# A change to a kernel

A Trainium2 kernel in Tile. Each change is traced through the code before it is run; then its result is given, and at the end why.

## The inputs

From the reference program:

~~~python
D_MODEL = 2048
BATCH = 1
SEQ = 256
DEPTH = 1
MEM_LEN = 256
EPS = 1e-6
NEG_INF = -1e30
D_FF = 5632
MIX_WIDTH = D_MODEL
GLA_WIDTH = MIX_WIDTH // 2
MOBA_WIDTH = MIX_WIDTH - GLA_WIDTH
GLA_HEADS = 4
GLA_DV = GLA_WIDTH // GLA_HEADS
GLA_DK = GLA_DV // 2
GLA_QK = GLA_HEADS * GLA_DK
GLA_GATE_RANK = 16
GLA_GATE_TAU = 16.0
GLA_CHUNK = 64
MOBA_DH = 128
MOBA_HEADS = MOBA_WIDTH // MOBA_DH
MOBA_BLOCK = 256
MOBA_TOPK = 3
MOBA_QCHUNK = 32
XATTN_HEADS = 4
XATTN_DH = 128
XATTN_WIDTH = XATTN_HEADS * XATTN_DH
IN_SPLITS = (GLA_QK, GLA_QK, GLA_WIDTH, GLA_WIDTH, GLA_GATE_RANK, MOBA_WIDTH, MOBA_WIDTH, MOBA_WIDTH)
W_IN_COLS = sum(IN_SPLITS)
kernel_name = "hymba_gla_moba_macaron_layer"
_drawn_inputs = setup_inputs
def setup_inputs(seed: int = 0) -> dict:
    key = jax.random.key(seed)
    ks = jax.random.split(key, 32)
    L = DEPTH
    def w(k, shape, fan_in):
        return jax.random.normal(k, shape, jnp.float32) * (fan_in ** -0.5)
    def gain(k, shape):
        return 1.0 + 0.05 * jax.random.normal(k, shape, jnp.float32)
    return {
        "x": jax.random.normal(ks[0], (BATCH, SEQ, D_MODEL), jnp.float32),
        "mem": jax.random.normal(ks[1], (BATCH, MEM_LEN, D_MODEL), jnp.float32),
        "ffn1_norm": gain(ks[2], (L, D_MODEL)),
        "ffn1_w_gate": w(ks[3], (L, D_MODEL, D_FF), D_MODEL),
        "ffn1_w_up": w(ks[4], (L, D_MODEL, D_FF), D_MODEL),
        "ffn1_w_down": w(ks[5], (L, D_FF, D_MODEL), D_FF),
        "mix_norm": gain(ks[6], (L, D_MODEL)),
        "w_in": w(ks[7], (L, D_MODEL, W_IN_COLS), D_MODEL),
        "gla_w_gate2": w(ks[8], (L, GLA_GATE_RANK, GLA_QK), GLA_GATE_RANK),
        "gla_b_gate2": 0.1 * jax.random.normal(ks[9], (L, GLA_QK), jnp.float32),
        "gla_out_norm": gain(ks[10], (L, GLA_DV)),
        "moba_q_norm": gain(ks[11], (L, MOBA_DH)),
        "moba_k_norm": gain(ks[12], (L, MOBA_DH)),
        "w_out": w(ks[13], (L, MIX_WIDTH, D_MODEL), MIX_WIDTH),
        "xattn_norm": gain(ks[14], (L, D_MODEL)),
        "mem_norm": gain(ks[15], (L, D_MODEL)),
        "xattn_w_q": w(ks[16], (L, D_MODEL, XATTN_WIDTH), D_MODEL),
        "xattn_w_kv": w(ks[17], (L, D_MODEL, 2 * XATTN_WIDTH), D_MODEL),
        "xattn_w_o": w(ks[18], (L, XATTN_WIDTH, D_MODEL), XATTN_WIDTH),
        "xattn_q_norm": gain(ks[19], (L, XATTN_DH)),
        "xattn_k_norm": gain(ks[20], (L, XATTN_DH)),
        "ffn2_norm": gain(ks[21], (L, D_MODEL)),
        "ffn2_w_gate": w(ks[22], (L, D_MODEL, D_FF), D_MODEL),
        "ffn2_w_up": w(ks[23], (L, D_MODEL, D_FF), D_MODEL),
        "ffn2_w_down": w(ks[24], (L, D_FF, D_MODEL), D_FF),
    }
def setup_inputs(seed=0):
    import zlib
    import numpy as np
    out = dict(_drawn_inputs(seed))
    spreads = {}
    factors = {'gla_b_gate2': 3.53,
     'gla_out_norm': 2.865,
     'moba_q_norm': 8.0,
     'moba_k_norm': 8.0,
     'xattn_norm': 8.0,
     'mem_norm': 8.0,
     'xattn_q_norm': 8.0,
     'xattn_k_norm': 8.0,
     'ffn2_norm': 3.029}
    for name, (base, spread) in spreads.items():
        noise = np.random.default_rng([zlib.crc32(name.encode()), seed]).standard_normal(out[name].shape)
        drawn = base * np.exp(spread * noise) if base else spread * noise
        out[name] = __import__('jax').numpy.asarray(drawn.astype(out[name].dtype))
    for name, factor in factors.items():
        out[name] = (out[name] * factor).astype(out[name].dtype)
    return out
~~~

## The kernel

This version passes the check below.

~~~python
import collections
from contextlib import ExitStack, contextmanager
import concourse.bass as bass
import concourse.tile as tile
from concourse import mybir
from concourse.masks import make_identity
from concourse._compat import with_exitstack
F32 = mybir.dt.float32
F32R = mybir.dt.float32r
BF16 = mybir.dt.bfloat16
AF = mybir.ActivationFunctionType
ALU = mybir.AluOpType
AX = mybir.AxisListType
PSUM = bass.MemoryType.PSUM
P = 128
D = 2048
T = 256
M = 256
NT = T // P
KC = D // P
DFF = 5632
NB = 512
EPS = 1e-6
NEG = -1e30
GH = 4
GDK = 128
GDV = 256
GQK = GH * GDK
GW = GH * GDV
RANK = 16
TAU = 16.0
CH = 64
NCH = T // CH
BH = 8
DH = 128
XH = 4
XW = XH * DH
OFF_Q, OFF_K, OFF_V, OFF_R = 0, GQK, 2 * GQK, 2 * GQK + GW
OFF_LR = OFF_R + GW
OFF_MQ = OFF_LR + RANK
OFF_MK = OFF_MQ + BH * DH
OFF_MV = OFF_MK + BH * DH
RAWS = 3
HIS = 6
T2K = 7
KINDS = "NSNSNSNN"
@with_exitstack
def hymba_layer(ctx: ExitStack, tc: tile.TileContext, x, mem, ffn1_norm, ffn1_w_gate, ffn1_w_up,
                ffn1_w_down, mix_norm, w_in, gla_w_gate2, gla_b_gate2, gla_out_norm, moba_q_norm,
                moba_k_norm, w_out, xattn_norm, mem_norm, xattn_w_q, xattn_w_kv, xattn_w_o,
                xattn_q_norm, xattn_k_norm, ffn2_norm, ffn2_w_gate, ffn2_w_up, ffn2_w_down, out):
    nc = tc.nc
    x, mem, out = x[0], mem[0], out[0]
    w1g, w1u, w1d = ffn1_w_gate[0], ffn1_w_up[0], ffn1_w_down[0]
    w2g, w2u, w2d = ffn2_w_gate[0], ffn2_w_up[0], ffn2_w_down[0]
    w_in, w_out = w_in[0], w_out[0]
    w_q, w_kv, w_o = xattn_w_q[0], xattn_w_kv[0], xattn_w_o[0]
    const = ctx.enter_context(tc.tile_pool(name="const", bufs=1))
    wp = ctx.enter_context(tc.tile_pool(name="wp", bufs=RAWS))
    act = ctx.enter_context(tc.tile_pool(name="act", bufs=1))
    small = ctx.enter_context(tc.tile_pool(name="small", bufs=2))
    pools = {}
    @contextmanager
    def phase(name, n_mm):
        with tc.tile_pool(name=f"mm{name}", bufs=n_mm, space=PSUM) as mm, \
                tc.tile_pool(name=f"aux{name}", bufs=8 - n_mm, space=PSUM) as aux, \
                tc.tile_pool(name=f"tmp{name}", bufs=2) as tmp, \
                tc.tile_pool(name=f"own{name}", bufs=1) as own:
            pools.update(mm=mm, aux=aux, tmp=tmp, own=own)
            yield
    count = [0]
    def nm(s):
        count[0] += 1
        return f"{s}_{count[0]}"
    x_sb = act.tile([P, NT, D], F32, tag="x", name="x_sb")
    norms = [ffn1_norm, mix_norm, xattn_norm, mem_norm, ffn2_norm]
    G1, GMIX, GX, GMEM, G2 = range(5)
    graw = const.tile([P, P], F32, name="graw")
    nc.sync.dma_start(graw[:KC, :], ffn1_norm.rearrange("o (c p) -> (o c) p", p=P))
    for t in range(NT):
        nc.sync.dma_start(x_sb[:, t, :NB], x[t * P:(t + 1) * P, :NB])
    warm = small.tile([P, 48], F32, tag="warm", name="warm", bufs=1)[:, :1]
    nc.vector.memset(warm, 0.0)
    nc.scalar.activation(warm, warm, AF.Silu)
    ident = const.tile([P, P], F32, name="ident")
    make_identity(nc, ident)
    gT1 = const.tile([P, 32], F32, name="gT1")[:, :KC]
    gT2 = const.tile([P, 96], F32, name="gT2")[:, :4 * KC + 4]
    gT = [gT1] + [gT2[:, i * KC:(i + 1) * KC] for i in range(4)]
    g_mq, g_mk, g_xq, g_xk = (gT2[:, 4 * KC + i:4 * KC + i + 1] for i in range(4))
    def turn_gains(src, dst, ps):
        n = src.shape[0]
        nc.tensor.transpose(ps[:, :n], src, ident[:n, :n])
        nc.scalar.activation(dst, ps[:, :n], AF.Copy)
    def aux_tile(shape):
        n = 1
        for s in shape[1:]:
            n *= s
        t = pools["aux"].tile([P, NB], F32, tag="aux", name=nm("aux"))[:, :n]
        if len(shape) == 3:
            t = t.rearrange("p (a b) -> p a b", a=shape[1])
        return t
    def act_tile(shape, tag, dtype=F32):
        return act.tile(shape, dtype, tag=tag, name=nm(tag))
    def own_tile(shape, tag, dtype=F32):
        return pools["own"].tile(shape, dtype, tag=tag, name=nm(tag))
    def tmp_tile(shape, tag, bufs=2, dtype=F32):
        return pools["tmp"].tile(shape, dtype, tag=tag, name=nm(tag), bufs=bufs)
    def half_kb(shape=(P, NB)):
        return tmp_tile(list(shape), "t2k", 8 if "mix" in pools else T2K)
    ahead = {}
    def raw_tile():
        return wp.tile([P, 4, NB], F32, tag="raw", name=nm("raw"))
    def load_raw(k0, c0, w, n=NB, step=4):
        raw = raw_tile()[:, :step, :n]
        nc.sync.dma_start(raw, w[k0 * P:(k0 + step) * P, c0:c0 + n].rearrange("(k p) n -> p k n", p=P))
        return raw
    def take_raw(k0, c0, w, n=NB, step=4):
        key = id(w), k0, c0
        return ahead.pop(key) if key in ahead else load_raw(k0, c0, w, n, step)
    def load_pair(k0, c0, wg, wu):
        raw = raw_tile()
        for dst, w in ((raw[:, 1:3, :], wg), (raw[:, 0:4:3, :], wu)):
            nc.sync.dma_start(dst, w[k0 * P:(k0 + 2) * P, c0:c0 + NB].rearrange("(k p) n -> p k n", p=P))
        return raw
    def split_to(hi, lo, src):
        nc.scalar.activation(hi, src, AF.Copy)
        nc.vector.tensor_tensor(lo, src, hi.bitcast(F32), op=ALU.subtract)
    def split_raw(raw):
        k, n = raw.shape[1:]
        bufs = 3 if "mix" in pools else HIS
        hi, lo = (tmp_tile([P, 2, NB], tag, bufs, F32R)[:, :k, :n] for tag in ("whi", "wlo"))
        split_to(hi, lo, raw)
        return [(hi[:, i, :], lo[:, i, :]) for i in range(k)]
    def mm3(p, a, w, start, stop):
        nc.tensor.matmul(p, a[0], w[0], start=start, stop=False)
        nc.tensor.matmul(p, a[0], w[1], start=False, stop=False)
        nc.tensor.matmul(p, a[1], w[0], start=False, stop=stop)
    def bank(n=NB):
        return pools["mm"].tile([P, NB], F32, tag="mm", name=nm("mm"))[:, :n]
    class Block:
        def __init__(self, a, w, c0, nk, done, w_k0=0, n=NB):
            self.a, self.w, self.c0, self.nk, self.w_k0, self.n = a, w, c0, nk, w_k0, n
            self.done = done
            self.ps = [bank(n) for _ in range(NT)]
        def step(self, k0, nk=4):
            hi, lo = self.a
            k2 = k0
            while k2 < k0 + nk:
                raw = take_raw(self.w_k0 + k2, self.c0, self.w, self.n, min(4, k0 + nk - k2))
                for i in range(0, raw.shape[1], 2):
                    ws = split_raw(raw[:, i:i + 2])
                    for t in range(NT):
                        s = slice(t * P, (t + 1) * P)
                        for k, w in enumerate(ws, k2 + i):
                            mm3(self.ps[t], (hi[:, k, s], lo[:, k, s]), w, k == 0,
                                k == self.nk - 1)
                k2 += raw.shape[1]
            pump()
            if k0 + nk == self.nk:
                self.done(self.ps)
    class Pair:
        def __init__(self, a, wg, wu, c0):
            self.a, self.wg, self.wu, self.c0 = a, wg, wu, c0
            self.p = {n: bank() for n in ("p1", "r6", "r7", "p2", "r5", "r3", "q4")}
            self.left = {n: KINDS.count("S") + (0 if n in ("p1", "r6", "r7") else 1) *
                         KINDS.count("N") for n in self.p}
            self.total = dict(self.left)
        def add(self, name, a, w, last):
            first = self.total[name] == self.left[name] and name not in self.begun
            self.begun.add(name)
            mm3(self.p[name], a, w, first, last and self.left[name] == 1)
            if last:
                self.left[name] -= 1
        begun = None
        def step(self, q):
            if self.begun is None:
                self.begun = set()
            a = self.a
            raw = load_pair(2 * q, self.c0, self.wg, self.wu)
            g, u2 = raw[:, 1:3], raw[:, 3:4]
            if KINDS[q] == "N":
                gs, us = split_raw(g), split_raw(raw[:, 0:4:3])
                for name, t, ws in (("p2", 0, gs), ("q4", 1, gs), ("r3", None, us), ("r5", 1, us)):
                    for i, w in enumerate(ws):
                        x = a.diff(2 * q + i) if t is None else a.plain(t, 2 * q + i)
                        self.add(name, x, w, i == 1)
            else:
                sa, sb = (tmp_tile([P, 2, NB], "st") for _ in range(2))
                nc.vector.tensor_tensor(sa, raw[:, 1:4:2], raw[:, 0:1].to_broadcast([P, 2, NB]),
                                        op=ALU.add)
                nc.vector.tensor_tensor(sb[:, 0:1], sa[:, 0:1], u2, op=ALU.add)
                nc.vector.tensor_tensor(sb[:, 1, :], sb[:, 0, :], raw[:, 2, :], op=ALU.add)
                gs, (us,) = split_raw(g), split_raw(u2)
                sums = split_raw(sa) + split_raw(sb)
                e, o = 2 * q, 2 * q + 1
                for name, x, w in (("p1", a.plain(0, e), gs[0]), ("p2", a.plain(0, o), gs[1]),
                                   ("r3", a.comb(3, q), us),
                                   ("r5", a.comb(0, q), sums[0]), ("r7", a.comb(2, q), sums[1]),
                                   ("r6", a.comb(1, q), sums[2]), ("q4", a.plain(1, o), sums[3])):
                    self.add(name, x, w, True)
            pump()
        def early(self):
            self.p1, self.v2, self.v3 = half_kb(), half_kb(), half_kb()
            nc.scalar.activation(self.p1, self.p["p1"], AF.Copy)
            nc.vector.tensor_tensor(self.v2, self.p["r6"], self.p1, op=ALU.subtract)
            nc.vector.tensor_tensor(self.v3, self.p["r7"], self.v2, op=ALU.add)
        def gates(self):
            c = half_kb()
            nc.vector.tensor_tensor(c, self.p["p2"], self.p1, op=ALU.add)
            yield c
            c = half_kb()
            nc.vector.tensor_tensor(c, self.p["q4"], self.v3, op=ALU.subtract)
            yield c
        def ups(self):
            c = self.v2
            nc.vector.tensor_tensor(c, self.p["r3"], c, op=ALU.add)
            nc.vector.tensor_tensor(c, self.p["r5"], c, op=ALU.add)
            yield c
            c = self.v3
            nc.vector.tensor_tensor(c, self.p["r5"], c, op=ALU.add)
            yield c
    behind = collections.deque()
    def pump():
        while behind:
            try:
                next(behind[0])
                return
            except StopIteration:
                behind.popleft()
    def drain():
        while behind:
            pump()
    def run_blocks(specs, late=False, gap=4):
        specs = list(specs)
        if late:
            pair = [Block(*sp) for sp in specs[:2]]
            for b in pair:
                for k in range(0, b.nk - gap, gap):
                    b.step(k, gap)
            drain()
            for b in pair:
                b.step(b.nk - gap, gap)
            specs = specs[2:]
        for sp in specs:
            b = Block(*sp)
            for k in range(0, b.nk, 4):
                b.step(k)
    def rsqrt_of(ss, n, tag):
        shape = list(ss.shape)
        v = small.tile(shape, F32, tag="v", name=nm("v"))
        r = small.tile(shape, F32, tag=tag + "r", name=nm("r"))
        q = small.tile(shape, F32, tag="q", name=nm("q"))
        nc.vector.tensor_scalar(v, ss, 1.0 / n, EPS, op0=ALU.mult, op1=ALU.add)
        nc.scalar.activation(r, v, AF.Sqrt)
        nc.vector.reciprocal(r, r)
        nc.vector.tensor_tensor(q, r, r, op=ALU.mult)
        nc.vector.tensor_tensor(q, q, v, op=ALU.mult)
        nc.vector.tensor_scalar(q, q, -0.5, 1.5, op0=ALU.mult, op1=ALU.add)
        nc.vector.tensor_tensor(r, r, q, op=ALU.mult)
        return r
    def sumsq(src, dst):
        junk = tmp_tile([P, NB], "junk", 1, BF16)
        n = src.shape[-1]
        nc.scalar.activation(junk[:, :n], src, AF.Square, accum_out=dst)
    def norm_block(c, j, t, gi, hi, lo, ss, pt=None):
        pt = aux_tile([P, 4, P]) if pt is None else pt.rearrange("p (a b) -> p a b", a=4)
        for i in range(4):
            nc.tensor.transpose(pt[:, i, :], c[:, i * P:(i + 1) * P], ident)
        xg = tmp_tile([P, 4, P], "xg", 2 if "mix" in pools else 3)
        g = gT[gi][:, 4 * j:4 * j + 4]
        nc.vector.tensor_tensor(xg, pt, g[:, :, None].to_broadcast([P, 4, P]), op=ALU.mult)
        s = (slice(None), slice(4 * j, 4 * j + 4), slice(t * P, (t + 1) * P))
        split_to(hi[s], lo[s], xg)
        sumsq(c, ss[:, t, j:j + 1])
        return xg
    def finish_norm(ss):
        tot = small.tile([P, NT], F32, tag="sst", name=nm("sst"))
        nc.vector.tensor_reduce(tot, ss, axis=AX.X, op=ALU.add)
        return rsqrt_of(tot, D, "n")
    class Normed:
        def __init__(self, gi, pairs=False):
            self.gi, self.pairs, self.hi = gi, pairs, None
        def begin(self):
            self.hi, self.lo = (act_tile([P, KC, T], tag, F32R) for tag in ("xhi", "xlo"))
            self.ss = small.tile([P, NT, 4], F32, tag="ss", name=nm("ss"))
            if self.pairs:
                self.s = [q for q in range(KC // 2) if KINDS[q] == "S"]
                self.n = [q for q in range(KC // 2) if KINDS[q] == "N"]
                self.e = [own_tile([P, len(self.s), 4, P], t, F32R) for t in ("eh", "el")]
                self.d = [own_tile([P, len(self.n), 2, P], t, F32R) for t in ("dh", "dl")]
        def block(self, j, spare=(None, None)):
            if self.hi is None:
                self.begin()
            x = [norm_block(x_sb[:, t, j * NB:(j + 1) * NB], j, t, self.gi, self.hi, self.lo,
                            self.ss, spare[t]) for t in range(NT)]
            if self.pairs:
                for q in (2 * j, 2 * j + 1):
                    self.sums(q, [y[:, 2 * q - 4 * j:2 * q - 4 * j + 2, :] for y in x])
            if j == 3:
                self.rstd = finish_norm(self.ss)
        def sums(self, q, x):
            f = tmp_tile([P, 4, P], "xg", 3)
            if KINDS[q] == "S":
                for out, x0, x1 in ((f[:, 0], x[1][:, 0], x[1][:, 1]),
                                    (f[:, 1], x[0][:, 0], f[:, 0]),
                                    (f[:, 2], x[1][:, 0], x[0][:, 0]),
                                    (f[:, 3], x[0][:, 1], f[:, 1])):
                    nc.vector.tensor_tensor(out, x0, x1, op=ALU.subtract)
                i = self.s.index(q)
                split_to(self.e[0][:, i], self.e[1][:, i], f)
            else:
                f = f[:, :2]
                nc.vector.tensor_tensor(f, x[0], x[1], op=ALU.subtract)
                i = self.n.index(q)
                split_to(self.d[0][:, i], self.d[1][:, i], f)
        def plain(self, t, k):
            s = slice(t * P, (t + 1) * P)
            return self.hi[:, k, s], self.lo[:, k, s]
        def comb(self, c, q):
            return tuple(e[:, self.s.index(q), c] for e in self.e)
        def diff(self, k):
            return tuple(d[:, self.n.index(k // 2), k % 2] for d in self.d)
        def behind(self, j):
            self.block(j)
            yield
        def __iter__(self):
            return iter((self.hi, self.lo))
    def ffn(a, wg, wu, wd, after):
        for b0, b1 in ((0, 4), (4, 8), (8, 11)):
            nk = 4 * (b1 - b0)
            hh = act_tile([P, KC, T], "bighi", F32R)
            hl = act_tile([P, KC, T], "biglo", F32R)
            def turn(b, h):
                for t in range(NT):
                    pt = aux_tile([P, 4, P])
                    for i in range(4):
                        nc.tensor.transpose(pt[:, i, :], h[t][:, i * P:(i + 1) * P], ident)
                    s = (slice(None), slice(4 * (b - b0), 4 * (b - b0) + 4),
                         slice(t * P, (t + 1) * P))
                    split_to(hh[s], hl[s], pt)
                    if t == 0:
                        yield
                yield
            sg = {}
            def gate_done(ps):
                for t in range(NT):
                    sg[t] = half_kb()
                    nc.scalar.activation(sg[t], ps[t], AF.Silu, scale=a.rstd[:, t:t + 1])
            def up_done(ps):
                h = [half_kb() for _ in range(NT)]
                for t in range(NT):
                    nc.vector.scalar_tensor_tensor(h[t], ps[t], a.rstd[:, t:t + 1], sg[t],
                                                   op0=ALU.mult, op1=ALU.mult)
                behind.append(turn(0, h))
            if b0 == 0:
                run_blocks([(a, wg, 0, KC, gate_done), (a, wu, 0, KC, up_done)], late=True)
            for b in range(max(b0, 1), b1):
                pair = Pair(a, wg, wu, b * NB)
                for q in range(KC // 2):
                    pair.step(q)
                    if q == KINDS.rindex("S"):
                        pair.early()
                h = []
                for t, (g, u) in enumerate(zip(list(pair.gates()), list(pair.ups()))):
                    r = a.rstd[:, t:t + 1]
                    nc.scalar.activation(g, g, AF.Silu, scale=r)
                    nc.vector.scalar_tensor_tensor(u, u, r, g, op0=ALU.mult, op1=ALU.mult)
                    h.append(u)
                behind.append(turn(b, h))
            def down_done(j):
                def f(ps):
                    for t in range(NT):
                        c = x_sb[:, t, j * NB:(j + 1) * NB]
                        nc.vector.scalar_tensor_tensor(c, ps[t], 0.5, c, op0=ALU.mult, op1=ALU.add)
                        if b1 == 11:
                            after(j, t)
                return f
            run_blocks([((hh, hl), wd, j * NB, nk, down_done(j), 4 * b0) for j in range(4)],
                       late=True)
    phases = [phase("a", 7)]
    phases[0].__enter__()
    def next_phase(name, n_mm):
        phases.pop().__exit__(None, None, None)
        phases.append(phase(name, n_mm))
        phases[0].__enter__()
    turn_gains(graw[:KC, :], gT1, bank())
    n1 = Normed(G1, True)
    def load_x(j):
        nc.sync.dma_start(x_sb[:, :, j * NB:(j + 1) * NB],
                          x[:, j * NB:(j + 1) * NB].rearrange("(t p) n -> p t n", p=P))
    def start():
        for j in range(1, 4):
            n1.block(j)
            yield
    def load_st(k0):
        raw = ahead[id(w1g), k0, 0] = tmp_tile([P, 2, NB], "st")
        nc.sync.dma_start(raw, w1g[k0 * P:(k0 + 2) * P, :NB].rearrange("(k p) n -> p k n", p=P))
    load_st(0)
    load_x(1)
    load_st(2)
    load_x(2)
    ahead[id(w1g), 4, 0] = load_raw(4, 0, w1g)
    load_x(3)
    ahead[id(w1g), 8, 0] = load_raw(8, 0, w1g)
    n1.block(0, (bank(), bank()))
    behind.append(start())
    pump()
    graw2 = half_kb()[:4 * KC + 4, :P]
    for i, g in enumerate(norms[1:]):
        nc.gpsimd.dma_start(graw2[i * KC:(i + 1) * KC, :], g.rearrange("o (c p) -> (o c) p", p=P))
    for i, g in enumerate((moba_q_norm, moba_k_norm, xattn_q_norm, xattn_k_norm)):
        nc.gpsimd.dma_start(graw2[4 * KC + i:4 * KC + i + 1, :], g)
    def other_gains():
        turn_gains(graw2, gT2, aux_tile([P, NB]))
        yield
    behind.append(other_gains())
    n2 = Normed(GMIX)
    def after1(j, t):
        if t == NT - 1:
            behind.append(n2.behind(j))
    ffn(n1, w1g, w1u, w1d, after1)
    next_phase("b", 4)
    pools["mix"] = True
    m_cum = pools["own"].tile([P, P], F32R, name="m_cum")
    m_tail = pools["own"].tile([P, P], F32R, name="m_tail")
    m_ch = pools["own"].tile([P, P], F32R, name="m_ch")[:, :2]
    mask = tmp_tile([P, P], "at", 4)
    nc.gpsimd.memset(mask, 1.0 / TAU)
    nc.gpsimd.affine_select(out=mask, in_=mask, compare_op=ALU.is_ge, fill=0.0, base=0,
                            pattern=[[1, P]], channel_multiplier=-1)
    nc.gpsimd.memset(mask[:CH, CH:], 0.0)
    nc.gpsimd.tensor_copy(m_cum, mask)
    mask = tmp_tile([P, P], "at", 4)
    nc.gpsimd.memset(mask, 1.0 / TAU)
    nc.gpsimd.affine_select(out=mask, in_=mask, compare_op=ALU.is_gt, fill=0.0, base=0,
                            pattern=[[-1, P]], channel_multiplier=1)
    nc.gpsimd.memset(mask[CH:, :CH], 0.0)
    nc.gpsimd.tensor_copy(m_tail, mask)
    mask = tmp_tile([P, P], "at", 4)[:, :2]
    nc.gpsimd.memset(mask, 0.0)
    nc.gpsimd.memset(mask[:CH, 0:1], 1.0 / TAU)
    nc.gpsimd.memset(mask[CH:, 1:2], 1.0 / TAU)
    nc.gpsimd.tensor_copy(m_ch, mask)
    early = own_tile([P, BH, T], "s8d")
    bg = early[:, 0:2].rearrange("p a b -> p (a b)")
    nc.sync.dma_start(bg, gla_b_gate2.to_broadcast([P, GQK]))
    go = pools["own"].tile([P, GDV], F32, name="go")
    nc.sync.dma_start(go, gla_out_norm.to_broadcast([P, GDV]))
    wg2 = early[:RANK, 2:4].rearrange("p a b -> p (a b)")
    nc.sync.dma_start(wg2, gla_w_gate2[0])
    oh = act_tile([P, KC, T], "bighi", F32R)
    ol = act_tile([P, KC, T], "biglo", F32R)
    v_sb = own_tile([P, NT, GW], "s8a")
    rg = own_tile([P, NT, GW], "s8b")
    qkT = own_tile([P, 2, GH, T], "s8c")
    ktail = own_tile([P, NT, GQK], "s4a")
    decay = own_tile([P, GH, P // GH], "decay")[:, :, :NCH]
    E = {}
    def scaled(dst, ps, rstd):
        for t in range(NT):
            nc.scalar.activation(dst(t), ps[t], AF.Copy, scale=rstd[:, t:t + 1])
    def v_done(j):
        return lambda ps: scaled(lambda t: v_sb[:, t, j * NB:(j + 1) * NB], ps, n2.rstd)
    R_CUTS = (0, 344, 688, GW)
    def r_done(j):
        c0, c1 = R_CUTS[j], R_CUTS[j + 1]
        def f(ps):
            if j == 2:
                lr = tmp_tile([P, NT, RANK], "S", 6)
                for t in range(NT):
                    nc.vector.tensor_scalar(lr[:, t, :], ps[t][:, c1 - c0:], n2.rstd[:, t:t + 1],
                                            None, op0=ALU.mult)
                behind.append(gates(lr))
            for t in range(NT):
                nc.scalar.activation(rg[:, t, c0:c1], ps[t][:, :c1 - c0], AF.Silu,
                                     scale=n2.rstd[:, t:t + 1])
                if j == 1:
                    c = rg[:, t, :].rearrange("p (h n) -> p h n", h=GH)
                    nc.gpsimd.tensor_tensor(c, c, go[:, None, :].to_broadcast([P, GH, GDV]),
                                            op=ALU.mult)
        return f
    def gates(lr):
        lrT = tmp_tile([RANK, NT, P], "S", 6)
        la = [tmp_tile([P, GQK], "t2k", 8, F32R) for _ in range(NT)]
        ll = own_tile([P, NT, GQK], "s4b", F32R)
        pt = aux_tile([P, NT, P])
        for t in range(NT):
            nc.tensor.transpose(pt[:RANK, t, :], lr[:, t, :], ident)
        nc.vector.tensor_copy(lrT, pt[:RANK])
        yield
        z = [tmp_tile([P, GQK], "xg") for _ in range(NT)]
        e = ktail
        for t in range(NT):
            pz = aux_tile([P, GQK])
            nc.tensor.matmul(pz, lrT[:, t, :], wg2, start=True, stop=True)
            nc.vector.tensor_tensor(z[t], pz, bg, op=ALU.add)
            nc.vector.scalar_tensor_tensor(e[:, t, :], z[t], -1.0, z[t], op0=ALU.mult, op1=ALU.min)
        yield
        nc.scalar.activation(e, e, AF.Exp)
        nc.scalar.activation(e, e, AF.Ln, bias=1.0)
        yield
        for t in range(NT):
            nc.vector.scalar_tensor_tensor(z[t], z[t], 0.0, e[:, t, :], op0=ALU.min,
                                           op1=ALU.subtract)
            split_to(la[t], ll[:, t, :], z[t])
        yield
        for t in range(NT):
            pb = aux_tile([P, GQK])
            nc.tensor.matmul(pb, m_cum, la[t], start=True, stop=False)
            nc.tensor.matmul(pb, m_cum, ll[:, t, :], start=False, stop=True)
            E["q", t] = half_kb()
            E["k", t] = half_kb()
            E["t", t] = half_kb()
            nc.scalar.activation(E["q", t], pb, AF.Exp)
            nc.scalar.activation(E["k", t], pb, AF.Exp, scale=-1.0)
            pb = aux_tile([P, GQK])
            nc.tensor.matmul(pb, m_tail, la[t], start=True, stop=False)
            nc.tensor.matmul(pb, m_tail, ll[:, t, :], start=False, stop=True)
            nc.scalar.activation(E["t", t], pb, AF.Exp)
            yield
        pd = aux_tile([P, GH, NCH])
        for h in range(GH):
            for t in range(NT):
                for i, src in enumerate((la[t], ll[:, t, :])):
                    nc.tensor.matmul(pd[:, h, 2 * t:2 * t + 2], src[:, h * GDK:(h + 1) * GDK],
                                     m_ch, start=i == 0, stop=i == 1)
        nc.scalar.activation(decay, pd, AF.Exp)
        yield
    def turn4(src, dst):
        for t in range(NT):
            pt = aux_tile([P, 4, P])
            for i in range(4):
                nc.tensor.transpose(pt[:, i, :], src[t][:, i * P:(i + 1) * P], ident)
            nc.vector.tensor_copy(dst[:, :, t * P:(t + 1) * P], pt)
        yield
    def q_done(ps):
        qd = [tmp_tile([P, GQK], "xg") for _ in range(NT)]
        rq = small.tile([P, NT], F32, tag="rq", name=nm("rq"))
        nc.vector.tensor_scalar(rq, n2.rstd, GDK ** -0.5, None, op0=ALU.mult)
        for t in range(NT):
            nc.vector.scalar_tensor_tensor(qd[t], ps[t], rq[:, t:t + 1], E["q", t], op0=ALU.mult,
                                           op1=ALU.mult)
        behind.append(turn4(qd, qkT[:, 0]))
    def k_done(ps):
        ki = [tmp_tile([P, GQK], "xg") for _ in range(NT)]
        for t in range(NT):
            r = n2.rstd[:, t:t + 1]
            nc.vector.scalar_tensor_tensor(ki[t], ps[t], r, E["k", t], op0=ALU.mult, op1=ALU.mult)
            nc.vector.scalar_tensor_tensor(ktail[:, t, :], ps[t], r, E["t", t], op0=ALU.mult,
                                           op1=ALU.mult)
        behind.append(turn4(ki, qkT[:, 1]))
        behind.append(gla())
    def gla():
        S, at, o = {}, {}, {}
        def first(h):
            for c in range(NCH - 1):
                t, r = divmod(c, 2)
                rows = slice(r * CH, (r + 1) * CH)
                pu = aux_tile([P, GDV])
                nc.tensor.matmul(pu, ktail[rows, t, h * GDK:(h + 1) * GDK],
                                 v_sb[rows, t, h * GDV:(h + 1) * GDV], start=True, stop=True)
                S[h, c + 1] = tmp_tile([P, GDV], "S", 6)
                if c == 0:
                    nc.vector.tensor_copy(S[h, 1], pu)
                else:
                    nc.vector.scalar_tensor_tensor(S[h, c + 1], S[h, c], decay[:, h, c:c + 1], pu,
                                                   op0=ALU.mult, op1=ALU.add)
            for t in range(NT):
                s = slice(t * P, (t + 1) * P)
                pa = aux_tile([P, P])
                nc.tensor.matmul(pa, qkT[:, 1, h, s], qkT[:, 0, h, s], start=True, stop=True)
                a = at[h, t] = tmp_tile([P, P], "at", 4)
                nc.gpsimd.memset(a[:CH, CH:], 0.0)
                nc.gpsimd.memset(a[CH:, :CH], 0.0)
                nc.scalar.activation(a[:CH, :CH], pa[:CH, :CH], AF.Copy)
                nc.scalar.activation(a[CH:, CH:], pa[CH:, CH:], AF.Copy)
                nc.gpsimd.affine_select(out=a, in_=a, compare_op=ALU.is_ge, fill=0.0, base=0,
                                        pattern=[[1, P]], channel_multiplier=-1)
        def second(h):
            po = aux_tile([P, NT, GDV])
            ss = small.tile([P, NT], F32, tag="gss", name=nm("gss"))
            for t in range(NT):
                nc.tensor.matmul(po[:, t, :], at[h, t], v_sb[:, t, h * GDV:(h + 1) * GDV],
                                 start=t == 0, stop=False, skip_group_check=True)
                for r in range(2):
                    c = 2 * t + r
                    if c:
                        nc.tensor.matmul(po[r * CH:(r + 1) * CH, t, :],
                                         qkT[:, 0, h, c * CH:(c + 1) * CH], S[h, c],
                                         start=False, stop=c == NCH - 1, skip_group_check=True)
            for t in range(NT):
                sumsq(po[:, t, :], ss[:, t:t + 1])
            ro = rsqrt_of(ss, GDV, "o")
            for t in range(NT):
                o[h, t] = tmp_tile([P, GDV], "o", 3)
                nc.vector.scalar_tensor_tensor(o[h, t], po[:, t, :], ro[:, t:t + 1],
                                               rg[:, t, h * GDV:(h + 1) * GDV],
                                               op0=ALU.mult, op1=ALU.mult)
        def third(h):
            pt = aux_tile([P, 2, T])
            for i in range(2):
                for t in range(NT):
                    nc.tensor.transpose(pt[:, i, t * P:(t + 1) * P],
                                        o[h, t][:, i * P:(i + 1) * P], ident)
            split_to(oh[:, 2 * h:2 * h + 2, :], ol[:, 2 * h:2 * h + 2, :], pt)
        for i in range(GH + 2):
            if i < GH:
                first(i)
                yield
            if 0 <= i - 2 < GH:
                third(i - 2)
                yield
            if 0 <= i - 1 < GH:
                second(i - 1)
                yield
    def head_norm(ps, rstd, gain, dst, then=None):
        qs = [half_kb() for _ in range(NT)]
        scaled(lambda t: qs[t], ps, rstd)
        for t in range(NT):
            sq = tmp_tile([P, NB], "xg")
            nc.scalar.activation(sq, qs[t], AF.Square)
            ss = small.tile([P, 4], F32, tag="hss", name=nm("hss"))
            nc.vector.tensor_reduce(ss, sq.rearrange("p (h n) -> p h n", h=4), axis=AX.X,
                                    op=ALU.add)
            r = rsqrt_of(ss, DH, "h")
            q3 = qs[t].rearrange("p (h n) -> p h n", h=4)
            nc.vector.tensor_tensor(q3, q3, r[:, :, None].to_broadcast([P, 4, DH]), op=ALU.mult)
        def turn():
            yield
            for t in range(NT):
                pt = aux_tile([P, 4, P])
                for i in range(4):
                    nc.tensor.transpose(pt[:, i, :], qs[t][:, i * P:(i + 1) * P], ident)
                nc.vector.tensor_scalar(dst[:, :, t * P:(t + 1) * P], pt, gain, None, op0=ALU.mult)
            yield
        behind.append(turn())
        if then is not None:
            behind.append(then)
    def softmax_rows(p, segs):
        sums = small.tile([P, 2], F32, tag="sums", name=nm("sums"))
        for i, s in enumerate(segs):
            m = small.tile([P, 1], F32, tag="mx", name=nm("mx"))
            nc.vector.tensor_reduce(m, p[:, s], axis=AX.X, op=ALU.max, negate=True)
            nc.scalar.activation(p[:, s], p[:, s], AF.Exp, bias=m, accum_out=sums[:, i:i + 1])
        nc.vector.reciprocal(sums, sums)
        for i, s in enumerate(segs):
            nc.vector.tensor_scalar(p[:, s], p[:, s], sums[:, i:i + 1], None, op0=ALU.mult)
    mixer = {}
    def moba_scores(heads):
        pT = mixer["pT"]
        p = {}
        def turn(h):
            pt = aux_tile([P, 3, P])
            for i in range(3):
                nc.tensor.transpose(pt[:, i, :], p[h][:, i, :], ident)
            nc.vector.tensor_copy(pT[:, h % 5], pt)
        for h in heads:
            psx = aux_tile([P, 3 * P])
            nc.tensor.matmul(psx[:, :P], mixer["mqT"][:, h, :P], mixer["mkT"][:, h, :P], start=True,
                             stop=True)
            nc.tensor.matmul(psx[:, P:], mixer["mqT"][:, h, P:], mixer["mkT"][:, h, :], start=True,
                             stop=True)
            p[h] = half_kb((P, 4, P))
            pf = p[h].rearrange("p a b -> p (a b)")
            nc.scalar.activation(pf[:, :3 * P], psx, AF.Copy, scale=DH ** -0.5)
            diag = p[h].rearrange("p (a b) n -> p a b n", a=2)[:, :, 0, :]
            nc.gpsimd.affine_select(out=diag, in_=diag, compare_op=ALU.is_ge, fill=NEG, base=0,
                                    pattern=[[0, 2], [-1, P]], channel_multiplier=1)
            softmax_rows(pf, (slice(0, P), slice(P, 3 * P)))
            if h - 1 in p:
                turn(h - 1)
            yield
        turn(heads[-1])
        yield
    def moba_out(heads):
        mv, pT = mixer["mv"], mixer["pT"]
        for h in heads:
            po = aux_tile([P, T])
            nc.tensor.matmul(po, mv[:, 0, h * DH:(h + 1) * DH], pT[:, h % 5, 0:2, :], start=True,
                             stop=False, skip_group_check=True)
            nc.tensor.matmul(po[:, P:], mv[:, 1, h * DH:(h + 1) * DH], pT[:, h % 5, 2, :],
                             start=False, stop=True, skip_group_check=True)
            split_to(oh[:, 8 + h, :], ol[:, 8 + h, :], po)
    def moba_second():
        it = moba_scores(range(4, 8))
        for h in range(4):
            moba_out([h])
            next(it)
            yield
        yield from it
    def mq_done(j):
        def f(ps):
            if j == 0:
                mixer["mqT"] = own_tile([P, BH, T], "s8d")
            head_norm(ps, n2.rstd, g_mq, mixer["mqT"][:, 4 * j:4 * j + 4, :])
        return f
    def mk_done(j):
        def f(ps):
            if j == 0:
                drain()
                mixer["mkT"] = own_tile([P, BH, T], "s8c")
                mixer["pT"] = own_tile([P, 5, 3, P], "s8b")
            head_norm(ps, n2.rstd, g_mk, mixer["mkT"][:, 4 * j:4 * j + 4, :],
                      moba_scores(range(4)) if j == 0 else None)
        return f
    def mv_done(j):
        def f(ps):
            if j == 0:
                drain()
                mixer["mv"] = own_tile([P, NT, BH * DH], "s8a")
            scaled(lambda t: mixer["mv"][:, t, j * NB:(j + 1) * NB], ps, n2.rstd)
            if j == 0:
                behind.append(moba_second())
        return f
    def in_block(off, done, n=NB):
        return (n2, w_in, off, KC, done, 0, n)
    def r_block(j):
        n = R_CUTS[j + 1] - R_CUTS[j] + (RANK if j == 2 else 0)
        return in_block(OFF_R + R_CUTS[j], r_done(j), n)
    run_blocks([r_block(2), in_block(OFF_V, v_done(0)), in_block(OFF_V + NB, v_done(1)),
                r_block(0), r_block(1), in_block(OFF_Q, q_done), in_block(OFF_K, k_done),
                in_block(OFF_MQ, mq_done(0)), in_block(OFF_MQ + NB, mq_done(1)),
                in_block(OFF_MK, mk_done(0)), in_block(OFF_MK + NB, mk_done(1)),
                in_block(OFF_MV, mv_done(0)), in_block(OFF_MV + NB, mv_done(1))], late=True)
    class Halves:
        def __init__(self, tags):
            self.parts = [own_tile([P, 8, M], t, F32R) for t in tags]
        def __getitem__(self, i):
            p, k, s = i
            if isinstance(k, slice):
                return self.parts[k.start // 8][p, k.start % 8:k.start % 8 + k.stop - k.start, s]
            return self.parts[k // 8][p, k % 8, s]
    memory = {}
    def moba_last():
        for h in (4, 6):
            moba_out([h, h + 1])
            yield
    def mem_norm_steps():
        def load(j):
            mb = [half_kb() for _ in range(NT)]
            for t in range(NT):
                nc.sync.dma_start(mb[t], mem[t * P:(t + 1) * P, j * NB:(j + 1) * NB])
            return mb
        mb = load(0)
        yield
        am = memory["a"] = Halves(("s8b", "s8c")), Halves(("s8d", "s8a"))
        ss = small.tile([P, NT, 4], F32, tag="ssm", name=nm("ss"))
        for j in range(4):
            nxt = load(j + 1) if j < 3 else None
            for t in range(NT):
                norm_block(mb[t], j, t, GMEM, *am, ss)
            mb = nxt
            yield
        memory["rstd"] = finish_norm(ss)
    n3 = Normed(GX)
    def add_done(n, j, more=None):
        def f(ps):
            for t in range(NT):
                c = x_sb[:, t, j * NB:(j + 1) * NB]
                nc.vector.tensor_tensor(c, ps[t], c, op=ALU.add)
            behind.append(n.behind(j))
            if more is not None:
                behind.append(more())
        return f
    drain()
    behind.append(moba_last())
    run_blocks([((oh, ol), w_out, j * NB, KC, add_done(n3, j, mem_norm_steps if j == 1 else None))
                for j in range(4)], late=True)
    drain()
    am = memory["a"]
    xqT = own_tile([P, XH, T], "s4a")
    xkT = own_tile([P, XH, M], "s4b")
    xpv = act_tile([P, 6, 2, T], "bighi")
    xv = xpv[:, 4:].rearrange("p a b c -> p a (b c)")
    xo = act_tile([P, 2, XH, T], "biglo", F32R)
    xo_h, xo_l = xo[:, 0], xo[:, 1]
    def read_scores():
        p = {}
        def turn(h):
            pt = aux_tile([P, 2, T])
            for t in range(NT):
                for k in range(2):
                    nc.tensor.transpose(pt[:, k, t * P:(t + 1) * P], p[h][:, 2 * t + k, :], ident)
            nc.vector.tensor_copy(xpv[:, h], pt)
        for h in range(XH):
            psx = aux_tile([P, NT, M])
            for t in range(NT):
                nc.tensor.matmul(psx[:, t, :], xqT[:, h, t * P:(t + 1) * P], xkT[:, h, :],
                                 start=True, stop=True)
            p[h] = half_kb((P, 4, P))
            pf = p[h].rearrange("p a b -> p (a b)")
            nc.scalar.activation(pf, psx.rearrange("p a b -> p (a b)"), AF.Copy, scale=DH ** -0.5)
            softmax_rows(pf, (slice(0, M), slice(M, 2 * M)))
            if h:
                turn(h - 1)
            yield
        turn(XH - 1)
        yield
    def read_out(heads):
        for h in heads:
            po = aux_tile([P, T])
            for k in range(2):
                nc.tensor.matmul(po, xv[:, k, h * DH:(h + 1) * DH], xpv[:, h, k, :], start=k == 0,
                                 stop=k == 1)
            split_to(xo_h[:, h, :], xo_l[:, h, :], po)
        yield
    def xv_done(j):
        def f(ps):
            scaled(lambda t: xv[:, t, j * 2 * DH:(j + 1) * 2 * DH], ps, memory["rstd"])
            behind.append(read_out((2 * j, 2 * j + 1)))
        return f
    run_blocks([(am, w_kv, 0, KC, lambda ps: head_norm(ps, memory["rstd"], g_xk, xkT)),
                (n3, w_q, 0, KC, lambda ps: head_norm(ps, n3.rstd, g_xq, xqT, read_scores())),
                (am, w_kv, XW, KC, xv_done(0), 0, 2 * DH),
                (am, w_kv, XW + 2 * DH, KC, xv_done(1), 0, 2 * DH)])
    next_phase("c", 7)
    del pools["mix"]
    n4 = Normed(G2, True)
    run_blocks([((xo_h, xo_l), w_o, j * NB, XH, add_done(n4, j)) for j in range(4)], late=True,
               gap=2)
    def after2(j, t):
        nc.sync.dma_start(out[t * P:(t + 1) * P, j * NB:(j + 1) * NB],
                          x_sb[:, t, j * NB:(j + 1) * NB])
    ffn(n4, w2g, w2u, w2d, after2)
    phases.pop().__exit__(None, None, None)
_INS = ["x", "mem", "ffn1_norm", "ffn1_w_gate", "ffn1_w_up", "ffn1_w_down", "mix_norm", "w_in",
        "gla_w_gate2", "gla_b_gate2", "gla_out_norm", "moba_q_norm", "moba_k_norm", "w_out",
        "xattn_norm", "mem_norm", "xattn_w_q", "xattn_w_kv", "xattn_w_o", "xattn_q_norm",
        "xattn_k_norm", "ffn2_norm", "ffn2_w_gate", "ffn2_w_up", "ffn2_w_down"]
_OUTS = [((1, 256, 2048), "float32")]
def kernel(**inputs):
    import numpy as _np
    import concourse.bacc as _bacc
    import concourse.tile as _tile
    from concourse import mybir as _mybir
    from concourse.bass_utils import run_bass_kernel_spmd as _run
    nc = _bacc.Bacc("TRN2", target_bir_lowering=False, num_devices=1)
    arrays, args = {}, []
    for name in _INS:
        a = _np.ascontiguousarray(inputs[name])
        arrays[f"in_{name}_dram"] = a
        args.append(nc.dram_tensor(f"in_{name}_dram", a.shape, _mybir.dt.from_np(a.dtype), kind="ExternalInput").ap())
    for i, (shape, dtype) in enumerate(_OUTS):
        dt = _mybir.dt.from_np(_np.dtype(dtype))
        args.append(nc.dram_tensor(f"out_{i}_dram", shape, dt, kind="ExternalOutput").ap())
    with _tile.TileContext(nc) as tc:
        hymba_layer(tc, *args)
    r = _run(nc, [arrays], core_ids=[0])
    got = tuple(r.results[0][f"out_{i}_dram"] for i in range(len(_OUTS)))
    return got[0]
~~~

## The check

Each version is built for the chip and then run in the instruction-level simulator with its race detector on. The run must end, and the outputs must be finite and agree with the reference within bounds. A version can fail by a data race, a semaphore race, a deadlock, NaN or inf, wrong values, a read of memory that it has not written, or a refusal by the build. The simulator fills memory that was never written with NaN and refuses most reads of bytes that still belong to an earlier tile. Tile gives a tile its slot at its first write; tiles of one tag take their slots in the order in which the code first writes them, while other ready work may be reordered; a deadlock over slots is found when the kernel is built.

## Change 1, to the kernel above

~~~diff
--- before.py
+++ after.py
@@ -123,9 +123,10 @@
         for dst, w in ((raw[:, 1:3, :], wg), (raw[:, 0:4:3, :], wu)):
             nc.sync.dma_start(dst, w[k0 * P:(k0 + 2) * P, c0:c0 + NB].rearrange("(k p) n -> p k n", p=P))
         return raw
+    last, first = [], []
     def split_to(hi, lo, src):
-        nc.scalar.activation(hi, src, AF.Copy)
-        nc.vector.tensor_tensor(lo, src, hi.bitcast(F32), op=ALU.subtract)
+        return (nc.scalar.activation(hi, src, AF.Copy),
+                nc.vector.tensor_tensor(lo, src, hi.bitcast(F32), op=ALU.subtract))
     def split_raw(raw):
         k, n = raw.shape[1:]
         bufs = 3 if "mix" in pools else HIS
@@ -144,6 +145,11 @@
             self.done = done
             self.ps = [bank(n) for _ in range(NT)]
         def step(self, k0, nk=4):
+            with ExitStack() as stack:
+                while first:
+                    stack.enter_context(tc.issue_after(first.pop()))
+                self.products(k0, nk)
+        def products(self, k0, nk):
             hi, lo = self.a
             k2 = k0
             while k2 < k0 + nk:
@@ -271,7 +277,7 @@
         g = gT[gi][:, 4 * j:4 * j + 4]
         nc.vector.tensor_tensor(xg, pt, g[:, :, None].to_broadcast([P, 4, P]), op=ALU.mult)
         s = (slice(None), slice(4 * j, 4 * j + 4), slice(t * P, (t + 1) * P))
-        split_to(hi[s], lo[s], xg)
+        last[:] = [i.ins for i in split_to(hi[s], lo[s], xg)]
         sumsq(c, ss[:, t, j:j + 1])
         return xg
     def finish_norm(ss):
@@ -294,11 +300,13 @@
                 self.begin()
             x = [norm_block(x_sb[:, t, j * NB:(j + 1) * NB], j, t, self.gi, self.hi, self.lo,
                             self.ss, spare[t]) for t in range(NT)]
+            if j == 3:
+                self.rstd = finish_norm(self.ss)
+            return x
+        def all_sums(self, j, x):
             if self.pairs:
                 for q in (2 * j, 2 * j + 1):
                     self.sums(q, [y[:, 2 * q - 4 * j:2 * q - 4 * j + 2, :] for y in x])
-            if j == 3:
-                self.rstd = finish_norm(self.ss)
         def sums(self, q, x):
             f = tmp_tile([P, 4, P], "xg", 3)
             if KINDS[q] == "S":
@@ -322,7 +330,7 @@
         def diff(self, k):
             return tuple(d[:, self.n.index(k // 2), k % 2] for d in self.d)
         def behind(self, j):
-            self.block(j)
+            self.all_sums(j, self.block(j))
             yield
         def __iter__(self):
             return iter((self.hi, self.lo))
@@ -384,15 +392,17 @@
         phases.pop().__exit__(None, None, None)
         phases.append(phase(name, n_mm))
         phases[0].__enter__()
-    turn_gains(graw[:KC, :], gT1, bank())
     n1 = Normed(G1, True)
     def load_x(j):
         nc.sync.dma_start(x_sb[:, :, j * NB:(j + 1) * NB],
                           x[:, j * NB:(j + 1) * NB].rearrange("(t p) n -> p t n", p=P))
     def start():
+        y = x0
         for j in range(1, 4):
-            n1.block(j)
-            yield
+            y, z = n1.block(j), y
+            n1.all_sums(j - 1, z)
+            yield
+        n1.all_sums(3, y)
     def load_st(k0):
         raw = ahead[id(w1g), k0, 0] = tmp_tile([P, 2, NB], "st")
         nc.sync.dma_start(raw, w1g[k0 * P:(k0 + 2) * P, :NB].rearrange("(k p) n -> p k n", p=P))
@@ -403,9 +413,11 @@
     ahead[id(w1g), 4, 0] = load_raw(4, 0, w1g)
     load_x(3)
     ahead[id(w1g), 8, 0] = load_raw(8, 0, w1g)
-    n1.block(0, (bank(), bank()))
+    with tc.manual_schedule(engines={nc.scalar.engine, nc.vector.engine}):
+        turn_gains(graw[:KC, :], gT1, bank())
+        x0 = n1.block(0, (bank(), bank()))
+    first.extend(last)
     behind.append(start())
-    pump()
     graw2 = half_kb()[:4 * KC + 4, :P]
     for i, g in enumerate(norms[1:]):
         nc.gpsimd.dma_start(graw2[i * KC:(i + 1) * KC, :], g.rearrange("o (c p) -> (o c) p", p=P))
~~~

### Trace

1. The hunks in order.
 - New lists `last, first`; `split_to` now returns its scalar and vector instructions.
 - `Block.step` wraps a new `products` in `tc.issue_after` for each entry of `first`.
 - `norm_block` stores the two split instructions in `last`.
 - `Normed.block` no longer calls `sums`. It returns its two `xg` tiles, and a new `all_sums(j, x)` holds the sums loop. `finish_norm` now comes ahead of the sums.
 - `behind` calls `self.all_sums(j, self.block(j))`.
 - `turn_gains` for `gT1` moves from before `n1` to just before block 0.
 - `start()` delays the sums by one block: `n1.block(j)` runs first, then `n1.all_sums(j - 1, z)`.
 - Block 0 and `turn_gains` stand under `tc.manual_schedule`, `first.extend(last)` follows, and the immediate `pump()` goes away.
 - The tags touched include `xg` in the tmp pool and `mm` in PSUM. No size or `bufs` changes.

2. `split_to`: its other callers (`split_raw`, `turn`, `sums`, `third`) ignore the value. The two instructions and their operands are the same as before. `first` and `last` are also the name of a function inside `gla` and of a local and a parameter in `Pair.add`; those are separate scopes and do not rebind the outer lists. Nothing is broken here.

3. `Block.step`: on the first step `first` holds the two instructions of block 0, t = 1. Each is popped and entered, and `products` then runs with scalar and vector instructions placed behind them. The instructions of block 0 were traced earlier, so an edge from later work to them points backward in program order. Later steps find `first` empty. No cycle comes from these edges.

4. The removed `pump()`: does a step read `xhi` before its block is traced? The first gate `Block` does step(0), which reads k 0..3 from block 0, then pumps: block 1. step(4) reads k 4..7, then pumps: block 2. step(8) reads k 8..11, then pumps: block 3, which sets `rstd`. The second `Block` does step(0), whose pump runs `n1.all_sums(3, y)`, meets StopIteration and goes on to `other_gains`. The final step(12) comes after `drain()`. Every write to `xhi`, and `rstd`, is traced ahead of its first read. `x0` is assigned before the generator body runs, since `start()` is lazy. This holds.

5. `turn_gains` moved: `gT1` is written in the block just ahead of `n1.block(0, ...)`, so `norm_block` reads it after its write. The `bank()` order is still gains, spare 0, spare 1, and the `mm` tag has 7 banks. The four banks of the late pair bring it to 7. No pressure. The bodies of `manual_schedule` and of the `.ins` attribute are not printed; nothing is concluded from them.

6. The `xg` tag. In phase a `"mix"` is not in `pools`, so `norm_block` asks `tmp_tile([P, 4, P], "xg", 3)` and `sums` asks `tmp_tile([P, 4, P], "xg", 3)`: one tag, three slots. Run by hand on the old order: block 0 wrote A (t = 0) and B (t = 1), then `sums(0)` wrote F0 in the third slot. `sums(1)` wrote F1 after F0 was released, reading A and B; then A and B were free. At most three tiles were live.

7. The new order:
 - block 0: A in slot 0 (t = 0), B in slot 1 (t = 1). Both are returned as `x0`.
 - first pump, `y, z = n1.block(1), x0`: `norm_block` t = 0 writes C in slot 2. `norm_block` t = 1 needs a fourth tile D.
 - only after that, `n1.all_sums(0, z)` traces `sums(0)` (kind N, `f = x[0] - x[1]`) and `sums(1)` (kind S), each with a fresh `xg` tile F.

8. Can D get a slot? A tile is released once all its accessors are done. A's accessors include `nc.vector.tensor_tensor(f, x[0], x[1], op=ALU.subtract)` of q = 0 and the four subtractions of q = 1; B's likewise. C's accessors include the sums of q = 2 and q = 3, traced still later, after block 2. So none of A, B, C can be released before some `f` is written.

9. Could `sums(0)` go ahead of D, letting A and B go? Its F0 is itself an `xg` tile, and tiles of one tag take their first writes in code order, so F0 comes after D. D waits for A's release, A's release waits for the instruction writing F0, and F0 waits behind D: a cycle. Lifting the order rule does not help, since F0 also needs a slot and all three hold A, B and C, each of which is pinned by a later `f`. The live need at that point is at least four `xg` tiles, against three slots.

10. Does a different tag or count rescue it? `tmp_tile` passes `bufs=bufs` straight to the pool; both sites give 3, and the diff edits neither. The `xg` tiles of phase b live in another pool (`tmpb`). `x0` and `y` are the raw tiles, not copies, so their bytes have to stay. Nothing closes the suspicion.

11. Remaining place: `behind` for `n2` and `n4` does block(j) then `all_sums(j, ...)` at once, so its peak is A, B, F: three tiles, as in step 6. That path is sound. Only `start()` overlaps two blocks.

12. Weighing: the slot cycle on `xg` in the first trip of `start()` does not depend on schedule or timing, and slot deadlocks are found while the kernel is built, before any value is computed. The unprinted `manual_schedule` is the only other uncertainty, and it covers block 0 alone. The forecast is a deadlock at the write of block 1's second `xg` tile.

Verdict before the run: it deadlocks (chance of passing: 4 in 100).

### Result

The version deadlocked.

~~~text
DeadlockException: Deadlock detected!
Tile aux_42_252 (needed by I-253, InstMatmult from kernel.py::275) is waiting for a slot of tag 'aux' of pool 'auxa' (bufs=1); all of that tag's slots are held by aux_33_198.
Tile xg_34_203 (needed by I-204, InstTensorTensor from kernel.py::278) is waiting for a slot of tag 'xg' of pool 'tmpa' (bufs=3); all of that tag's slots are held by xg_15_123, xg_17_133, xg_31_192.
Tile whi_80_443 (needed by I-445, InstActivation from kernel.py::128) is waiting for a slot of tag 'whi' of pool 'tmpa' (bufs=6); all of that tag's slots are held by whi_38_220, whi_40_236, whi_50_285, whi_52_301, whi_75_409, whi_77_425.
Tile raw_105_558 (needed by I-559, InstDMACopy from kernel.py::124) is waiting for a slot of tag 'raw' of pool 'wp' (bufs=3); all of that tag's slots are held by raw_79_441, raw_84_475, raw_91_513.
If the tiles on a line above must be live at the same time, raise bufs= for their tag or give some of them another tag.
  line 859, in kernel: with _tile.TileContext(nc) as tc:
~~~

## Trying a fix

Steps 7 to 9 found this fault. xg_34_203 is block 1's second tile; xg_15_123 and xg_17_133 are block 0's, xg_31_192 block 1's first, filling bufs=3. Delaying the sums needs four block tiles plus one f. The idle t2k slots can hold the block tiles.

~~~diff
--- before.py
+++ after.py
@@ -274,5 +274,5 @@
         for i in range(4):
             nc.tensor.transpose(pt[:, i, :], c[:, i * P:(i + 1) * P], ident)
-        xg = tmp_tile([P, 4, P], "xg", 2 if "mix" in pools else 3)
+        xg = tmp_tile([P, 4, P], "xg", 2) if "mix" in pools else half_kb((P, 4, P))
         g = gT[gi][:, 4 * j:4 * j + 4]
         nc.vector.tensor_tensor(xg, pt, g[:, :, None].to_broadcast([P, 4, P]), op=ALU.mult)
~~~

The t2k tag has seven slots. At the overlap it holds four block tiles and graw2, five in all, while each f uses xg. Block 3 gets slots once the first sums release block 0's pair, and gate_done comes after the drain. No pool grows: phase a already sums to about 205.5 KiB, so five xg slots would reach 209.5. The main remaining risk is a fault in the new ordering edges that the deadlock hid. Chance of passing: 87 in 100.

The patched version passed the check.

The run confirms that the norm tiles fit in `t2k` beside `graw2`, and that the ordering edges build and give right values; it was not run on a chip. The patch cures the fault and keeps the delayed sums. It gives up slack in `t2k`: outside the mix phase every norm block, those of `n4` and the first three of `n2` too, now draws on those seven slots; the last of `n2` is traced after `pools["mix"] = True` and still uses `xg`. The totals in KiB were not tested by the run.

## Why change 1 failed

The deciding rule is the checker's: tiles of one tag take their slots at their first writes, in code order, and a slot comes free only once all its tile's accessors are done. The `bufs` are the code's. Before the change each block's sums followed it at once, so two block tiles and one `f` were the most that `xg` had to hold. The patch cures the fault for the check.

On a chip. The build stops while the instructions are being ordered, so no program exists and nothing reaches a chip.

The trace in hindsight. The forecast was right, by the true cause; steps 7 to 9 decided it.

Step 8 is wrong in "the four subtractions of q = 1; B's likewise": A (`x[0]`) is read by three of the four, B (`x[1]`) by two. The pinning stands.

Step 9 is wrong in "Lifting the order rule does not help": with free order `sums(0)` could take the third slot before block 1's first tile, and after `sums(1)` block 0's two slots would come free, as in the kernel before the change. The rule is essential.

Step 11 is wrong for `n2` in "its peak is A, B, F": `Normed(GMIX)` has `pairs=False`, so `all_sums` does nothing and no `xg` tile is held for a later one; of the two only `n4` needs three. The step also leaves out `n3`, whose `behind` runs the same way as that of `n2`.

Steps 5 and 12 left the unprinted `manual_schedule` open; the patched version keeps it and passes. Step 12 is wrong in "it covers block 0 alone": `turn_gains` for `gT1` stands under it too.

Step 2's list of the other callers of `split_to` is short: `gates`, `moba_out` and `read_out` call it as well. They also ignore the value, so its conclusion stands.

To carry over. When a change delays the readers of a block's tiles past the next block, count the live tiles of that tag in code order, including the tile that the readers themselves take from the same tag, against its `bufs`.
